# A change to a kernel

A Trainium2 kernel in Tile. Each change is traced through the code before it is run; then its result is given, and at the end why.

## The inputs

From the reference program:

~~~python
D_MODEL = 1024
BATCH = 1
SEQ = 128
DEPTH = 1
DEC_BATCH = 1
DEC_SEQ = 512
PAST_LEN = 128
GRID_W = 64
N_HEADS = 8
HEAD_K = 128
HEAD_V = 128
QK_DIM = N_HEADS * HEAD_K
V_DIM = N_HEADS * HEAD_V
QKV_DIM = 2 * QK_DIM + V_DIM
CHUNK = 64
SHORT_CONV = 5
CONV_DIM = 512
CONV_WIDTH = 31
FF_DIM = ((8 * D_MODEL // 3 + 255) // 256) * 256
IN_DIM = QKV_DIM + V_DIM + 4 * N_HEADS + 2 * CONV_DIM + 2 * D_MODEL
SPLITS = (QKV_DIM, QKV_DIM + V_DIM, QKV_DIM + V_DIM + 4 * N_HEADS,
          QKV_DIM + V_DIM + 4 * N_HEADS + 2 * CONV_DIM)
EPS = 1e-6
kernel_name = "hybrid_deltanet_conformer_diffusion_step"
_first_inputs = setup_inputs
_narrow_inputs = setup_inputs
~~~

The reference program's inputs, by name, type and shape:

~~~text
x_prompt: float32 [1, 128, 1024]
x_sample: float32 [1, 512, 1024]
state_delta: float32 [1, 1, 2, 8, 128, 128]
c: float32 [1, 1024]
c_ctx: float32 [1024]
w_ada: float32 [1, 1024, 6144]
b_ada: float32 [1, 6144]
norm1: float32 [1, 1024]
w_in: float32 [1, 1024, 7200]
conv_qkv: float32 [1, 5, 3072]
a_log: float32 [1, 2, 8]
dt_bias: float32 [1, 2, 8]
norm_o: float32 [1, 128]
w_a_out: float32 [1, 1024, 1024]
conv_dw: float32 [1, 31, 512]
b_dw: float32 [1, 512]
ln_g: float32 [1, 512]
ln_b: float32 [1, 512]
w_b_out: float32 [1, 512, 1024]
w_o: float32 [1, 1024, 1024]
norm2: float32 [1, 1024]
w_gu: float32 [1, 1024, 5632]
w_down: float32 [1, 2816, 1024]
norm_f: float32 [1024]
~~~

## The kernel

This version passes the check below. Parts that the changes do not touch are left out, as marked.

~~~python
import math
from contextlib import ExitStack
from itertools import chain
import concourse.bass as bass
from concourse import mybir
from concourse.masks import make_identity
from concourse._compat import with_exitstack
F32 = mybir.dt.float32
F32R = mybir.dt.float32r
F16 = mybir.dt.float16
I32 = mybir.dt.int32
AF = mybir.ActivationFunctionType
ALU = mybir.AluOpType
PSUM = bass.MemoryType.PSUM
DRAM = bass.MemoryType.DRAM
P = 128
D = 1024
NK = D // P
H = 8
NCH = 5
COLS = 644
HALF = 322
OFF = [0, 130, 258, 386, 514]
SPANS = [(0, 128), (130, 512)]
FF = 2816
NF = FF // P
CW = 31
EPS = 1e-6
NEG = -1.0e30
C_Z, C_AB, C_GLU, C_GATE = 3072, 4096, 4128, 5152
GRP = ((0, 4), (4, 1))
ADA_ORDER = (0, 1, 2, 3)
CONV_RATE = 5
ADA_RATE = 1
PRI_A, PRI_B = 800, 400
def chain_late(make):
    yield from make()
@with_exitstack
def hybrid_step(ctx, tc, I, O, dbg=None):
    nc = tc.nc
    es = ctx.enter_context
    V, S_, G, PE = nc.vector, nc.scalar, nc.gpsimd, nc.tensor
    sb = es(tc.tile_pool(name="sb", bufs=1))
    dr = es(tc.tile_pool(name="dr", bufs=1, space=DRAM))
    ps = es(tc.tile_pool(name="ps", bufs=4, space=PSUM))
    BUFS = {"wr": 2, "wl": 2, "wh": 2, "sub": 3, "H": 4, "K": 4, "Q": 3, "C": 4, "F": 2, "dd": 3, "v2": 3, "S": 1}
    SIZE = {"wr": 1024, "wl": 1024, "wh": 1024, "sub": 1024, "H": 4 * COLS, "K": 4 * COLS,
            "Q": 4 * COLS, "C": 2 + COLS, "F": COLS, "dd": 256, "v2": 512, "S": 512}
    def T_(tag, name, dt=F32, cols=None):
        return sb.tile([P, cols or SIZE[tag]], dt, tag=tag, name=name, bufs=BUFS[tag])
    def const(name, shape, dt=F32):
        return sb.tile(list(shape), dt, name=name, bufs=1)
    def mm_ps():
        return ps.tile([P, 512], F32, tag="mm", name="mm")
    def sm_ps(dt=F32):
        return ps.tile([P, 512], dt, tag="sm", name="sm")
    def g3(ap, a):
        return ap.rearrange("p (a b) -> p a b", a=a)
    def bc(ap, shape):
        return ap.to_broadcast(shape)
    def dump(name, ap):
        if dbg is not None and name in dbg:
            nc.sync.dma_start(out=dbg[name], in_=ap.bitcast(F32) if ap.dtype == F32R else ap)
    def split(hi, lo, x, lo_eng=None):
        S_.activation(hi, x, AF.Copy)
        (lo_eng or V).tensor_tensor(out=lo, in0=x, in1=hi.bitcast(F32), op=ALU.subtract)
    def order(ins, before):
        tc.add_manual_dep(ins.ins, before.ins.name,
                          mybir.DependencyInfo(mybir.DependencyClass.NoSync, mybir.DependencyReason.DATA),
                          reason="order")
    def load_w(src, lo_eng=None, after=None):
        a, b = src.shape[1], src.shape[2]
        n = a * b
        wr = T_("wr", "wr")
        ld = nc.sync.dma_start(out=g3(wr[:, :n], a), in_=src)
        if after is not None:
            order(ld, after)
        wh = T_("wh", "wh", F32R)
        wl = T_("wl", "wl", F32R)
        split(wh[:, :n], wl[:, :n], wr[:, :n], lo_eng or G)
        return g3(wh[:, :n], a), g3(wl[:, :n], a)
    def cols_of(w, c0, n=P):
        return w[:, c0:c0 + n].rearrange("(k p) c -> p k c", p=P)
    def proj(w, xh, xl, nk):
        pp = (mm_ps(), mm_ps())
        wh, wl = w
        for kt in range(nk):
            for j, (a, b) in enumerate(((wh, xh), (wh, xl), (wl, xh))):
                for hf in range(2):
                    PE.matmul(pp[hf][:, :HALF], a[:, kt, :],
                              b[kt // 4][:, kt % 4, hf * HALF:(hf + 1) * HALF],
                              start=(kt == 0 and j == 0), stop=(kt == nk - 1 and j == 2))
        return pp
    def halves(pp, ap):
        for hf in range(2):
            yield pp[hf][:, :HALF], ap[:, hf * HALF:(hf + 1) * HALF]
    def rms_scale(out, ss, n):
        V.tensor_scalar(out=out, in0=ss, scalar1=1.0 / n, scalar2=EPS, op0=ALU.mult, op1=ALU.add)
        G.tensor_tensor(out=out, in0=out, in1=bc(mhalf, list(out.shape)), op=ALU.pow)
    x_rows = [I["x_prompt"][0]] + [I["x_sample"][0, 128 * i:128 * i + 128] for i in range(4)]
    w_in, w_ada = I["w_in"][0], I["w_ada"][0]
    wao, wbo, wo, wgu, wd = (I[k][0] for k in ("w_a_out", "w_b_out", "w_o", "w_gu", "w_down"))
    def load_x(n):
        t = T_("Q", f"x{n}")
        x3 = g3(t[:, :2560], NCH)
        c = slice(512 * n, 512 * n + 512)
        nc.sync.dma_start(out=x3[:, 0, :], in_=I["x_prompt"][0][:, c])
        nc.sync.dma_start(out=x3[:, 1:, :], in_=I["x_sample"][0][:, c].rearrange("(i p) c -> p i c", p=P))
        return x3
    rows = T_("dd", "rows")[:, :P]
    G.memset(rows, 0.0)
    for k, (nm, n) in enumerate((("c_ctx", 8), ("c", 8), ("norm1", 8), ("norm2", 8))):
        src = I[nm] if nm == "c_ctx" else I[nm][0]
        nc.sync.dma_start(out=rows[8 * k:8 * k + 8, :], in_=src.rearrange("(a b) -> a b", b=P))
    nc.sync.dma_start(out=rows[32:64, :], in_=I["b_ada"][0, 2 * D:].rearrange("(a b) -> a b", b=P))
    xs = [load_x(0), load_x(1)]
    ident = const("ident", [P, P])
    make_identity(nc, ident)
    ident16 = const("ident16", [P, P], F16)
    V.tensor_copy(ident16, ident)
    mhalf = const("mhalf", [P, 1])
    G.memset(mhalf, -0.5)
    maskadd = const("maskadd", [P, 2, P])
    off16 = const("off16", [P, 2, P], F16)
    vA = const("colA", [P, 5, 24])
    vB = const("colB", [P, P])
    vC = const("colC", [P, 48])
    modA = const("modA", [P, NK, 2])
    modB = const("modB", [P, NK, 2])
    mod4 = const("mod4", [P, 4, NK, 2])
    mod2B, mod2A = mod4[:, 1], mod4[:, 2]
    sc = const("sc", [P, NK, 32])
    gdr = dr.tile([2, 2, D], F32, name="gdr")
    gcd = dr.tile([2, H, NCH, P], F32, name="gcd")
    ogd = dr.tile([H, P, COLS], F32, name="ogd")
    zd = dr.tile([H, P, COLS], F32, name="zd")
    tgd = dr.tile([2 * NK, P, COLS], F32, name="tgd")
    mad = dr.tile([NK, P, COLS], F32, name="mad")
    ucd = dr.tile([4, P, COLS], F32, name="ucd")
    atd = dr.tile([2, 2, NCH, P, 2, P], F32, name="atd")
    pc = sm_ps()
    PE.transpose(pc[:, :P], rows, ident)
    V.tensor_copy(vC[:, :32], pc[:, :32])
    V.tensor_copy(mod4.rearrange("p a b r -> p (a b) r"), bc(pc[:, 32:64].unsqueeze(2), [P, 32, 2]))
    th = T_("dd", "th")[:, :16]
    S_.activation(th, vC[:, 0:16], AF.Tanh, scale=0.5)
    V.scalar_tensor_tensor(out=th, in0=th, scalar=1.0, in1=vC[:, 0:16], op0=ALU.add, op1=ALU.mult)
    G.memset(sc, 0.0)
    for r in range(2):
        V.tensor_scalar(out=sc[:, :, r], in0=th[:, 8 * r:8 * r + 8], scalar1=0.5, scalar2=None, op0=ALU.mult)
    ss = const("ss", [P, NCH, 2])
    s1 = const("s1", [P, NCH])
    hh = [g3(T_("H", f"hh{q}", F32R), 4) for q in range(2)]
    hl = [g3(T_("H", f"hl{q}", F32R), 4) for q in range(2)]
    xT = [g3(T_("K", f"xT{q}"), 4) for q in range(2)]
    for q in range(2):
        G.memset(xT[q][:, :, 128:130], 0.0)
        G.memset(xT[q][:, :, 642:644], 0.0)
    for n in range(2):
        for i in range(NCH):
            junk = T_("C", "junk")
            S_.activation(junk[:, :512], xs[n][:, i, :], AF.Square, accum_out=ss[:, i, n:n + 1])
    V.tensor_tensor(out=s1, in0=ss[:, :, 0], in1=ss[:, :, 1], op=ALU.add)
    rms_scale(s1, s1, D)
    for n in range(2):
        for i in range(NCH):
            V.tensor_scalar(out=xs[n][:, i, :], in0=xs[n][:, i, :], scalar1=s1[:, i:i + 1], scalar2=None,
                            op0=ALU.mult)
            pt = sm_ps()
            for k in range(4):
                PE.transpose(pt[:, 128 * k:128 * k + 128], xs[n][:, i, 128 * k:128 * k + 128], ident)
            dst = xT[n][:, :, OFF[i]:OFF[i] + P]
            if i % 2 == 0:
                S_.activation(dst, g3(pt, 4), AF.Copy)
            else:
                V.tensor_copy(dst, g3(pt, 4))
    for pr in range(4):
        ws = []
        for j in range(2):
            w = T_("K" if j == 0 else "Q", f"wada{pr}{j}")[:, :2048].rearrange("p (k c) -> p k c", k=NK)
            nc.sync.dma_start(out=w, in_=cols_of(w_ada, 1024 * j + 256 * pr, 256))
            ws.append(w)
        br = T_("dd", "br")[:, :P]
        for g in range(4):
            j, k = g // 2, g % 2
            c0 = 1024 * j + 256 * pr + 128 * k
            nc.sync.dma_start(out=br[32 * g:32 * g + 32, :], in_=I["b_ada"][0, c0:c0 + P].partition_broadcast(32))
        pa = sm_ps()
        for kk in range(NK):
            for g in range(4):
                j, k = g // 2, g % 2
                PE.matmul(pa[32 * g:32 * g + 32, :P], sc[:, kk, :], ws[j][:, kk, 128 * k:128 * k + 128],
                          start=(kk == 0), stop=(kk == NK - 1), tile_position=(0, 32 * g))
        V.tensor_tensor(out=br, in0=pa[:, :P], in1=br, op=ALU.add)
        pt = sm_ps()
        PE.transpose(pt[:, :P], br, ident)
        for k in range(2):
            kt = 2 * pr + k
            V.tensor_copy(modB[:, kt, :], pt[:, 32 * k:32 * k + 2])
            V.tensor_scalar(out=modA[:, kt, :], in0=pt[:, 64 + 32 * k:66 + 32 * k], scalar1=1.0,
                            scalar2=vC[:, 16 + kt:17 + kt], op0=ALU.add, op1=ALU.mult)
            xk = xT[kt // 4][:, kt % 4, :]
            for r, (c0, n) in enumerate(SPANS):
                v = xk[:, c0:c0 + n]
                V.tensor_scalar(out=v, in0=v, scalar1=modA[:, kt, r:r + 1], scalar2=modB[:, kt, r:r + 1],
                                op0=ALU.mult, op1=ALU.add)
            split(hh[kt // 4][:, kt % 4, :], hl[kt // 4][:, kt % 4, :], xk)
    for q in range(2):
        dump(f"h{q}", hh[q])
    wabr = g3(T_("sub", "wabr"), NK)
    G.memset(wabr, 0.0)
    for j in range(2):
        nc.sync.dma_start(out=wabr[:, :, 32 * j:32 * j + 16], in_=cols_of(w_in, C_AB + 16 * j, 16))
    wabh = T_("sub", "wabh", F32R)
    wabl = T_("sub", "wabl", F32R)
    split(wabh, wabl, wabr.rearrange("p a b -> p (a b)"))
    pp = proj((g3(wabh, NK), g3(wabl, NK)), hh, hl, NK)
    abT = T_("F", "abT")
    for s, d in halves(pp, abT):
        S_.activation(d, s, AF.Copy)
    rows2 = T_("dd", "rows2")
    G.memset(rows2[96:128, :P], 0.0)
    nc.sync.dma_start(out=rows2[0:120, :P], in_=I["conv_qkv"][0].rearrange("k (t c) -> (k t) c", c=P))
    nc.sync.dma_start(out=rows2[0:124, P:], in_=I["conv_dw"][0].rearrange("k (t c) -> (k t) c", c=P))
    nc.sync.dma_start(out=rows2[124:128, P:], in_=I["b_dw"][0].rearrange("(a b) -> a b", b=P))
    rows3 = T_("dd", "rows3")[:, :P]
    G.memset(rows3, 0.0)
    nc.sync.dma_start(out=rows3[0:4, :], in_=I["ln_g"][0].rearrange("(a b) -> a b", b=P))
    nc.sync.dma_start(out=rows3[4:8, :], in_=I["ln_b"][0].rearrange("(a b) -> a b", b=P))
    nc.sync.dma_start(out=rows3[8:9, :], in_=I["norm_o"])
    pv = sm_ps()
    PE.transpose(pv[:, 0:128], rows2[:, :P], ident)
    PE.transpose(pv[:, 128:256], rows2[:, P:], ident)
    PE.transpose(pv[:, 256:384], rows3, ident)
    V.tensor_copy(vA.rearrange("p a b -> p (a b)"), pv[:, :120])
    V.tensor_scalar(out=vB[:, 0:124], in0=pv[:, 128:252], scalar1=0.5, scalar2=None, op0=ALU.mult)
    V.tensor_copy(vB[:, 124:128], pv[:, 252:256])
    V.tensor_scalar(out=vC[:, 32:41], in0=pv[:, 256:265], scalar1=0.5, scalar2=None, op0=ALU.mult)
    NY = NCH * 32
    tx = T_("F", "tx")
    dtb = const("dtb", [P, 16])
    nc.sync.dma_start(out=dtb, in_=I["dt_bias"][0].rearrange("a b -> (a b)").partition_broadcast(P))
    ex = tx[:, :NY + 16]
    nc.sync.dma_start(out=ex[:, NY:], in_=I["a_log"][0].rearrange("a b -> (a b)").partition_broadcast(P))
    y = tx[:, 256:256 + NY].rearrange("p (a b c) -> p a b c", a=NCH, b=2)
    yf = tx[:, 256:256 + NY]
    def exact_exp(out, x, tmp):
        n = x.shape[1]
        k, r, u = (tmp[:, j * n:(j + 1) * n] for j in range(3))
        ki = tmp[:, 3 * n:4 * n].bitcast(I32)
        V.tensor_scalar(out=r, in0=x, scalar1=-87.0, scalar2=87.0, op0=ALU.max, op1=ALU.min)
        V.tensor_scalar(out=k, in0=r, scalar1=1.4426950408889634, scalar2=12582912.0, op0=ALU.mult, op1=ALU.add)
        V.tensor_scalar(out=k, in0=k, scalar1=12582912.0, scalar2=None, op0=ALU.subtract)
        V.scalar_tensor_tensor(out=r, in0=k, scalar=-0.693359375, in1=r, op0=ALU.mult, op1=ALU.add)
        V.scalar_tensor_tensor(out=r, in0=k, scalar=2.12194440e-4, in1=r, op0=ALU.mult, op1=ALU.add)
        V.tensor_scalar(out=ki, in0=k, scalar1=127.0, scalar2=8388608.0, op0=ALU.add, op1=ALU.mult)
        V.tensor_scalar(out=u, in0=r, scalar1=1.0 / math.factorial(7), scalar2=None, op0=ALU.mult)
        for j in range(6, 0, -1):
            V.scalar_tensor_tensor(out=u, in0=u, scalar=1.0 / math.factorial(j), in1=r, op0=ALU.add, op1=ALU.mult)
        V.scalar_tensor_tensor(out=out, in0=u, scalar=1.0, in1=ki.bitcast(F32), op0=ALU.add, op1=ALU.mult)
    for c0, cn in GRP:
        pt = g3(sm_ps(), 4)
        for c in range(cn):
            PE.transpose(pt[:, c, :], abT[:, OFF[c0 + c]:OFF[c0 + c] + P], ident)
        V.tensor_tensor(out=y[:, c0:c0 + cn, 0, :], in0=pt[:, :cn, 0:16], in1=bc(dtb.unsqueeze(1), [P, cn, 16]),
                        op=ALU.add)
        V.tensor_scalar(out=y[:, c0:c0 + cn, 1, :], in0=pt[:, :cn, 32:48], scalar1=-1.0, scalar2=None, op0=ALU.mult)
    V.scalar_tensor_tensor(out=ex[:, :NY], in0=yf, scalar=-1.0, in1=yf, op0=ALU.mult, op1=ALU.min)
# ... lines 269 to 272 left out
    V.tensor_scalar(out=u, in0=e, scalar1=2.0, scalar2=None, op0=ALU.add)
    V.reciprocal(out=u, in_=u)
    V.tensor_tensor(out=s, in0=e, in1=u, op=ALU.mult)
    V.tensor_tensor(out=s2, in0=s, in1=s, op=ALU.mult)
    NT = 8
    V.tensor_scalar(out=u, in0=s2, scalar1=1.0 / (2 * NT + 1), scalar2=None, op0=ALU.mult)
    for k in range(NT - 1, 0, -1):
        V.scalar_tensor_tensor(out=u, in0=u, scalar=1.0 / (2 * k + 1), in1=s2, op0=ALU.add, op1=ALU.mult)
    V.scalar_tensor_tensor(out=u, in0=u, scalar=1.0, in1=s, op0=ALU.add, op1=ALU.mult)
    V.tensor_scalar(out=yf, in0=yf, scalar1=0.0, scalar2=None, op0=ALU.max)
    V.scalar_tensor_tensor(out=yf, in0=u, scalar=2.0, in1=yf, op0=ALU.mult, op1=ALU.add)
    gl_ = T_("dd", "gl")
    NG = 2 * H * NCH
    def v4(ap):
        return ap.rearrange("p (d h c) -> p d h c", d=2, h=H)
    g, lb = gl_[:, 0:NG], gl_[:, NG:2 * NG]
    for d in range(2):
        V.scalar_tensor_tensor(out=v4(g)[:, d].rearrange("p h c -> p c h"), in0=y[:, :, 0, 8 * d:8 * d + 8],
                               scalar=-1.0, in1=bc(ex[:, NY + 8 * d:NY + 8 * d + 8].unsqueeze(1), [P, NCH, H]),
                               op0=ALU.mult, op1=ALU.mult)
        V.tensor_scalar(out=v4(lb)[:, d].rearrange("p h c -> p c h"), in0=y[:, :, 1, 8 * d:8 * d + 8],
# ... lines 294 to 301 left out
        G.affine_select(out=tri[:, 0, d, :], in_=tri[:, 0, d, :], pattern=[[sg, P]], compare_op=ALU.is_ge,
                        fill=0.0, base=0, channel_multiplier=-sg)
        G.affine_select(out=tri[:, 1, d, :], in_=tri[:, 1, d, :], pattern=[[-sg, P]], compare_op=ALU.is_gt,
                        fill=0.0, base=0, channel_multiplier=sg)
        G.affine_select(out=tri[:, 2, d, :], in_=tri[:, 2, d, :], pattern=[[0, P]], compare_op=ALU.is_ge,
                        fill=0.0, base=(63 if d == 0 else -64), channel_multiplier=-sg)
        G.affine_select(out=maskadd[:, d, :], in_=maskadd[:, d, :], pattern=[[sg, P]], compare_op=ALU.is_ge,
                        fill=NEG, base=0, channel_multiplier=-sg)
        o4 = off16[:, d, :].rearrange("p (b r) -> p b r", b=4)
        G.affine_select(out=o4, in_=o4, pattern=[[32 * sg, 4], [0, 32]], compare_op=ALU.is_gt, fill=0.0,
                        base=(0 if d == 0 else -31), channel_multiplier=-sg)
    V.tensor_tensor(out=tri[:, 2], in0=tri[:, 0], in1=tri[:, 2], op=ALU.subtract)
    dec = const("dec", [P, 3, NG])
    bcol, neg_eg = const("bcol", [P, NG]), const("neg_eg", [P, NG])
    gc = const("gc", [P, NG])
    pg = sm_ps()
    for d in range(2):
        r = slice(40 * d, 40 * d + 40)
        for k in range(3):
            PE.matmul(pg[:, 80 * k + 40 * d:80 * k + 40 * d + 40], tri[:, k, d, :], g[:, r], start=True, stop=True)
    ones = T_("dd", "ones")[:, :P]
    G.memset(ones, 1.0)
    PE.matmul(pg[:, 240:320], ones, g, start=True, stop=True)
    V.tensor_copy(gc, pg[:, 160:240])
    V.tensor_tensor(out=bcol, in0=lb, in1=gc, op=ALU.subtract)
    V.tensor_copy(dec[:, 0, :], pg[:, 0:80])
    V.tensor_tensor(out=dec[:, 1, :], in0=pg[:, 80:160], in1=lb, op=ALU.add)
    V.tensor_copy(dec[:, 2, :], pg[:, 240:320])
    decf = dec.rearrange("p a b -> p (a b)")
    dtmp = T_("sub", "dtmp")[:, :960]
    exact_exp(decf, decf, dtmp)
    eg, wk, egl = (v4(dec[:, j, :]) for j in range(3))
    V.tensor_scalar(out=neg_eg, in0=dec[:, 0, :], scalar1=-1.0, scalar2=None, op0=ALU.mult)
    neg_eg, bcol = v4(neg_eg), v4(bcol)
    pt = sm_ps()
    PE.transpose(pt[:NG, :P], gc, ident)
    gcr0 = T_("dd", "gcr0")[:, :P]
    V.tensor_copy(gcr0[:NG, :], pt[:NG, :P])
    nc.sync.dma_start(out=gcd.rearrange("d h c i -> (d h c) i"), in_=gcr0[:NG, :])
    dump("gc", gc)
    y32s = [const("y32", [P, 512])]
    L16 = [const(f"L16{i}", [P, 4, P], F16) for i in range(9)]
    XA = [const(f"XA{i}", [P, 4, P], F16) for i in range(5)]
    XB = [const(f"XB{i}", [P, 4, P], F16) for i in range(5)]
    for t in XB:
        G.memset(t, 0.0)
    def proj_in(col, after=None):
        return proj(load_w(cols_of(w_in, col), after=after), hh, hl, NK)
    def conv_silu(pp, ct, out):
        ci = T_("C", "ci")
        G.memset(ci[:, 0:2], 0.0)
        for s, d in halves(pp, ci[:, 2:]):
            S_.activation(d, s, AF.Copy)
        acc = T_("C", "acc")
        n = 642
        for s, d in halves(pp, acc):
            S_.activation(d, s, AF.Copy, scale=vA[:, 2, ct:ct + 1])
        for k in (0, 1, 3, 4):
            V.scalar_tensor_tensor(out=acc[:, :n], in0=ci[:, k:k + n], scalar=vA[:, k, ct:ct + 1],
                                   in1=acc[:, :n], op0=ALU.mult, op1=ALU.add)
        S_.activation(ci[:, :n], acc[:, :n], AF.Tanh, scale=0.5)
        out = acc if out is None else out
        V.scalar_tensor_tensor(out=out[:, :n], in0=ci[:, :n], scalar=1.0, in1=acc[:, :n], op0=ALU.add, op1=ALU.mult)
        return out
    def t_chunks(src, fn):
        for c0, cn in GRP:
            pt = g3(sm_ps(), 4)
            for c in range(cn):
                PE.transpose(pt[:, c, :], src(c0 + c), ident)
            fn(c0, cn, pt[:, :cn, :])
    sj = const("sj", [P, P], F16)
    class Head:
        pass
    def head_qkv(h, T):
        kt_ = T_("K", "K")
        k3 = kt_.rearrange("p (a b) -> p a b", a=4)
        T.q2 = k3[:, 0, :]
        T.kT, T.ktok, T.vtok = (k3[:, j, :640].rearrange("p (c i) -> p c i", c=NCH) for j in (1, 2, 3))
        ssq = sb.tile([P, 2, NCH], F32, tag="ssq", name="ssq", bufs=4)
        T.rn = rn = sb.tile([P, 2, NCH], F32, tag="rn", name="rn", bufs=4)
        got = G.memset(k3[:, 3, 640:], 0.0)
        def take(j, keep):
            def fn(c0, cn, pt):
                for c in range(cn):
                    S_.activation(sj, pt[:, c, :], AF.Square, accum_out=ssq[:, j, c0 + c:c0 + c + 1])
                if keep is not None:
                    S_.activation(keep[:, c0:c0 + cn, :], pt, AF.Copy)
            return fn
        def norm(j):
            V.tensor_scalar(out=rn[:, j], in0=ssq[:, j], scalar1=4 * EPS, scalar2=None, op0=ALU.add)
            G.tensor_tensor(out=rn[:, j], in0=rn[:, j], in1=bc(mhalf, [P, NCH]), op=ALU.pow)
        k2 = conv_silu(proj_in(1024 + 128 * h, got), 8 + h, None)
        flush()
        yield 7.0
        pp = proj_in(128 * h, got)
        t_chunks(lambda c: k2[:, OFF[c]:OFF[c] + P], take(1, T.ktok))
        norm(1)
        V.tensor_tensor(out=T.ktok, in0=T.ktok, in1=bc(rn[:, 1, :].unsqueeze(2), [P, NCH, P]), op=ALU.mult)
        conv_silu(pp, h, T.q2)
        yield 9.0
        pp = proj_in(2048 + 128 * h, got)
        t_chunks(lambda c: T.q2[:, OFF[c]:OFF[c] + P], take(0, None))
        norm(0)
        t_chunks(lambda c: T.ktok[:, c, :],
                 lambda c0, cn, pt: S_.activation(T.kT[:, c0:c0 + cn, :], pt, AF.Copy))
        v2 = conv_silu(pp, 16 + h, None)
        late.append(lambda: t_chunks(
            lambda c: v2[:, OFF[c]:OFF[c] + P],
            lambda c0, cn, pt: S_.activation(T.vtok[:, c0:c0 + cn, :], pt, AF.Copy, scale=0.5)))
        yield 9.0
    late = []
    def flush():
        while late:
            late.pop(0)()
    def v5(t):
        return t[:, :2560].rearrange("p (d h c i) -> p d h c i", d=2, h=2, c=NCH)
    def pair_prep(p, TT, R, ready):
        Bt = T_("Q", "Bt")
        Bn = v5(Bt)
        Bf = Bt[:, :2560].rearrange("p (n i) -> p n i", n=20)
        for j_ in range(2):
            h = 2 * p + j_
            while not ready(h):
                yield 0
            T = TT[j_]
            cs = {}
            for c in range(NCH):
                dd = g3(T_("dd", "dd"), 2)
                cs[c] = dd
                nc.sync.dma_start(out=dd, in_=gcd[:, h, c].partition_broadcast(P))
                G.tensor_tensor(out=dd, in0=dd, in1=maskadd, op=ALU.add)
                for d in range(2):
                    S_.activation(dd[:, d, :], dd[:, d, :], AF.Exp, bias=bcol[:, d, h, c:c + 1])
            for c0 in range(0, NCH, 2):
                pt = g3(sm_ps(), 4)
                cc = range(c0, min(c0 + 2, NCH))
                for c in cc:
                    j = 2 * (c - c0)
                    PE.matmul(pt[:, j, :], T.kT[:, c, :], T.kT[:, c, :], start=True, stop=True)
                    PE.matmul(pt[:, j + 1, :], T.kT[:, c, :], T.q2[:, OFF[c]:OFF[c] + P], start=True, stop=True)
                for c in cc:
                    j = 2 * (c - c0)
                    V.scalar_tensor_tensor(out=Bn[:, :, j_, c, :], in0=bc(pt[:, j:j + 1, :], [P, 2, P]), scalar=-1.0,
                                           in1=cs[c], op0=ALU.mult, op1=ALU.mult)
                    V.tensor_tensor(out=cs[c], in0=bc(pt[:, j + 1:j + 2, :], [P, 2, P]), in1=cs[c], op=ALU.mult)
                    nc.sync.dma_start(out=atd[p % 2, :, c, :, j_, :].rearrange("d p i -> p d i"), in_=cs[c])
            for d in range(2):
                v = Bn[:, d, j_]
                G.affine_select(out=v, in_=v, pattern=[[0, NCH], [1, P]], compare_op=ALU.not_equal, fill=-1.0,
                                base=0, channel_multiplier=-1)
            yield 12.0
        Cc = T_("sub", "Cc").rearrange("p (n c) -> p n c", n=32)
        G.memset(Cc[:, 20:, :], 0.0)
        for b in range(4):
            r = slice(32 * b, 32 * b + 32)
            S_.activation(Cc[r, 0:10, :], Bf[r, 0:10, 32 * b:32 * b + 32], AF.Copy)
            V.transpose(out=Cc[r, 10:20, :], in_=Bf[r, 10:20, 32 * b:32 * b + 32])
        M = T_("sub", "M").rearrange("p (n c) -> p n c", n=32)
        V.transpose(out=M, in_=Cc.rearrange("p n c -> p c n"))
        Xf = T_("sub", "X")
        X = Xf.rearrange("p (n c) -> p n c", n=32)
        G.affine_select(out=X, in_=M, pattern=[[1, 32], [-1, 32]], compare_op=ALU.is_gt, fill=0.0, base=0,
                        channel_multiplier=0)
        tmp = sb.tile([P, 256], F32, tag="stmp", name="stmp", bufs=1)
        for j in range(1, 31):
            n = 31 - j
            t = tmp[:, :n * j].rearrange("p (r c) -> p r c", r=n)
            (V if p < 2 else G).tensor_tensor(out=t, in0=bc(M[:, j + 1:, j:j + 1], [P, n, j]), in1=bc(X[:, j:j + 1, 0:j], [P, n, j]),
                            op=ALU.mult)
            (V if p < 2 else G).tensor_tensor(out=X[:, j + 1:, 0:j], in0=X[:, j + 1:, 0:j], in1=t, op=ALU.add)
        G.memset(Xf[:, 0:1024:33], 1.0)
        T1 = T_("sub", "T1").rearrange("p (n c) -> p n c", n=32)
        T2 = T_("sub", "T2").rearrange("p (n c) -> p n c", n=32)
        V.transpose(out=T1, in_=X.rearrange("p r c -> p c r"))
        V.transpose(out=T2, in_=X)
        R.Bt, R.Bn, R.T1, R.T2 = Bt, Bn, T1, T2
        yield 25.0
    def pair_inverse(R):
        Bt, Bn, T1, T2 = R.Bt, R.Bn, R.T1, R.T2
        groups = [((0, 4, k % 2, 4 * (k // 2)),) for k in range(4)] + [((0, 2, 0, 8), (2, 2, 1, 8))]
        for k, parts in enumerate(groups):
            G.memset(XA[k], 0.0)
            for o, cnt, d, n0 in parts:
                n0 += 10 * d
                for b in range(4):
                    r = slice(32 * b, 32 * b + 32)
                    for dst, src in ((XA[k], T1 if d == 0 else T2), (XB[k], T2 if d == 0 else T1)):
                        S_.activation(dst[r, o:o + cnt, 32 * b:32 * b + 32],
# ... lines 490 to 492 left out
        def invert(k):
# ... lines 494 to 496 left out
            if k < 4:
# ... lines 498 to 500 left out
                def v(t):
                    return t
            else:
                B4, off = Bd[:, :, 8:10, :], off16.unsqueeze(2)
                shape = [P, 2, 2, P]
                def v(t):
                    return t.rearrange("p (a b) i -> p a b i", a=2)
            blocks = [B4[:, j, :] if k < 4 else B4[:, j // 2, j % 2, :] for j in range(4)]
            G.tensor_tensor(out=v(ct), in0=B4, in1=bc(off, shape), op=ALU.mult)
            yield
            def mm4(lhs, rhs):
                pt = g3(sm_ps(), 4)
                for j in range(4):
                    PE.matmul(pt[:, j, :], lhs[j], rhs[:, j, :], start=True, stop=True)
                return pt
            def l4(t):
                return [t[:, j, :] for j in range(4)]
            S_.activation(a, mm4(l4(ct), xa), AF.Copy)
            S_.activation(atr, mm4(l4(xa), ct), AF.Copy)
# ... lines 520 to 524 left out
            yield
            ptr = g3(sm_ps(F16), 4)
            for j in range(4):
                PE.transpose(ptr[:, j, :], yt[:, j, :], ident16)
            y32 = g3(y32s[k % 2], 4)
            S_.activation(y32, ptr, AF.Copy)
# ... lines 531 to 542 left out
    def pair_scan(p, TT, R):
        Y1 = R.Y1
        R.oacc = oacc = sb.tile([P, 2, NCH, P], F32, tag="oacc", name="oacc", bufs=1)
        S = None
        seen = set()
        DJ = [(d, j) for d in range(2) for j in range(2)]
        def q4(ap):
            return ap.rearrange("p (d j i) -> p d j i", d=2, j=2)
        for step in range(NCH):
# ... lines 552 to 556 left out
            if step == 1:
                S = q4(T_("S", "S"))
# ... lines 559 to 617 left out
    def pair_out(p, TT, R):
        oacc = R.oacc
        so = sb.tile([P, 3, 2, NCH], F32, tag="so", name="so", bufs=2)
# ... lines 621 to 625 left out
        V.tensor_tensor(out=fo, in0=cq, in1=cq, op=ALU.mult)
        V.tensor_tensor(out=fo, in0=fo, in1=sso, op=ALU.mult)
        V.tensor_scalar(out=fo, in0=fo, scalar1=1.0 / 128, scalar2=EPS, op0=ALU.mult, op1=ALU.add)
        G.tensor_tensor(out=fo, in0=fo, in1=bc(mhalf.unsqueeze(2), [P, 2, NCH]), op=ALU.pow)
        V.tensor_tensor(out=fo, in0=fo, in1=cq, op=ALU.mult)
# ... lines 631 to 652 left out
    def og_tiles():
        oh.append(g3(T_("K", "oh", F32R), 4))
        ol.append(g3(T_("K", "ol", F32R), 4))
    def og_split(h, t):
        split(oh[h // 4][:, h % 4, :], ol[h // 4][:, h % 4, :], t)
    def og_load(h):
        t = T_("sub", "og")[:, :COLS]
        nc.sync.dma_start(out=t, in_=ogd[h])
        og_split(h, t)
    def tap(k, t4):
        return vB[:, 4 * k + t4:4 * k + t4 + 1]
    def glu(t4):
        conv_some(1000)
        u = T_("F", "u")
        tu = T_("C", "tu")[:, :COLS]
        for s, d in halves(proj_in(C_GLU + 512 + 128 * t4), tu):
            S_.activation(d, s, AF.Tanh, scale=0.5)
        yield 7.0
        for hf, (s, d) in enumerate(halves(proj_in(C_GLU + 128 * t4), u)):
            V.scalar_tensor_tensor(out=d, in0=tu[:, hf * HALF:(hf + 1) * HALF], scalar=1.0, in1=s,
                                   op0=ALU.add, op1=ALU.mult)
        conv_q.append(glu_conv(t4, u))
        yield 7.0
    def glu_conv(t4, u):
        acc = T_("F", "uacc")
        V.tensor_scalar(out=acc, in0=u, scalar1=tap(15, t4), scalar2=vB[:, 124 + t4:125 + t4],
                        op0=ALU.mult, op1=ALU.add)
# ... lines 680 to 698 left out
    def conv_some(n):
        while n > 0 and conv_q:
            if next(conv_q[0], 0) is None:
                n -= 1
            else:
                conv_q.pop(0)
    def gate_z(h):
        pz = proj_in(C_Z + 128 * h)
        t = T_("C", "tz")[:, :COLS]
        for s, d in halves(pz, t):
            S_.activation(d, s, AF.Tanh, scale=0.5)
        for s, d in halves(pz, t):
            V.scalar_tensor_tensor(out=d, in0=d, scalar=1.0, in1=s, op0=ALU.add, op1=ALU.mult)
        nc.sync.dma_start(out=zd[h], in_=t)
        yield 7.0
    def gate_m(m):
        t = T_("C", "tgt")[:, :COLS]
        for s, d in halves(proj_in(C_GATE + 128 * m), t):
            S_.activation(d, s, AF.Tanh, scale=0.5)
        nc.sync.dma_start(out=tgd[m], in_=t)
        yield 7.0
    def ada_parts():
        for cb in ADA_ORDER:
            for kt in range(NK):
                w = T_("wr", "wada")
                c0 = 2048 + 1024 * cb
                nc.sync.dma_start(out=w, in_=w_ada[128 * kt:128 * kt + 128, c0:c0 + 1024])
                pa = mm_ps()
                for cc in range(NK):
                    PE.matmul(pa[:, 2 * cc:2 * cc + 2], w[:, 128 * cc:128 * cc + 128], sc[:, kt, 0:2],
                              start=True, stop=True)
                V.tensor_tensor(out=mod4[:, cb], in0=mod4[:, cb], in1=g3(pa[:, :16], NK), op=ALU.add)
                yield
            if cb == 2:
                V.scalar_tensor_tensor(out=mod4[:, 2], in0=mod4[:, 2], scalar=1.0,
                                       in1=bc(vC[:, 24:32].unsqueeze(2), [P, NK, 2]), op0=ALU.add, op1=ALU.mult)
            if cb in (0, 3):
                pt = mm_ps()
                PE.transpose(pt[:16, :P], mod4[:, cb].rearrange("p a b -> p (a b)"), ident)
                gr = T_("dd", "gr")[:16, :P]
                V.tensor_copy(gr, pt[:16, :P])
                nc.sync.dma_start(out=gdr[cb // 3].rearrange("r (c p) -> c r p", p=P), in_=gr)
    def ada_some(n):
        for _ in range(n):
            next(ada, None)
    ada = ada_parts()
    def conv_branch():
        conv_some(1000)
        uc = g3(T_("H", "uc"), 4)
        for t4 in range(4):
            nc.sync.dma_start(out=uc[:, t4, :], in_=ucd[t4])
        for i in range(NCH):
            pt = mm_ps()
            for t4 in range(4):
                PE.transpose(pt[:, 128 * t4:128 * t4 + 128], uc[:, t4, OFF[i]:OFF[i] + P], ident)
            st = sb.tile([P, 10], F32, tag="st", name="st", bufs=2)
            V.bn_stats(out=st[:, 0:6], in_=pt)
            V.bn_aggr(out=st[:, 6:8], in_=st[:, 0:6])
            V.tensor_scalar(out=st[:, 8:9], in0=st[:, 7:8], scalar1=EPS, scalar2=None, op0=ALU.add)
            G.tensor_tensor(out=st[:, 8:9], in0=st[:, 8:9], in1=mhalf, op=ALU.pow)
            z = T_("C", "zn")[:, :512]
            V.tensor_scalar(out=z, in0=pt, scalar1=st[:, 6:7], scalar2=st[:, 8:9], op0=ALU.subtract, op1=ALU.mult)
            p2 = mm_ps()
            for t4 in range(4):
                PE.transpose(p2[:, 128 * t4:128 * t4 + 128], z[:, 128 * t4:128 * t4 + 128], ident)
            for t4 in range(4):
                S_.activation(uc[:, t4, OFF[i]:OFF[i] + P], p2[:, 128 * t4:128 * t4 + 128], AF.Identity,
                              scale=vC[:, 32 + t4:33 + t4], bias=vC[:, 36 + t4:37 + t4])
            yield 1.5
        G.memset(uc[:, :, 128:130], 0.0)
        G.memset(uc[:, :, 642:644], 0.0)
        sh = [g3(T_("H", "sh", F32R), 4)]
        sl = [g3(T_("H", "sl", F32R), 4)]
        for t4 in range(4):
            t = T_("F", "tsw")
            S_.activation(t, uc[:, t4, :], AF.Tanh)
            V.scalar_tensor_tensor(out=t, in0=t, scalar=1.0, in1=uc[:, t4, :], op0=ALU.add, op1=ALU.mult)
            split(sh[0][:, t4, :], sl[0][:, t4, :], t)
        dump("sconv", sh[0])
        yield 4.0
        for m in range(NK):
            tb = T_("F", "tb")
            nc.sync.dma_start(out=tb, in_=tgd[NK + m])
            for s, d in halves(proj(load_w(cols_of(wbo, 128 * m)), sh, sl, 4), tb):
                V.scalar_tensor_tensor(out=d, in0=d, scalar=1.0, in1=s, op0=ALU.add, op1=ALU.mult)
            nc.sync.dma_start(out=tgd[NK + m], in_=tb)
            yield 4.0
    def merge_first():
        for m in range(NK):
            ta = T_("F", "ta")
            nc.sync.dma_start(out=ta, in_=tgd[m])
            for s, d in halves(proj(load_w(cols_of(wao[:512], 128 * m)), oh, ol, 4), ta):
                V.scalar_tensor_tensor(out=d, in0=d, scalar=1.0, in1=s, op0=ALU.add, op1=ALU.mult)
            nc.sync.dma_start(out=mad[m], in_=ta)
            yield 4.0
    aux = T_("Q", "aux")
    aux_at = aux[:, :512]
    y32s.append(aux[:, 512:1024])
    L16 += [aux[:, 1024 + 256 * k:1280 + 256 * k].bitcast(F16).rearrange("p (a b) -> p a b", a=4) for k in range(6)]
    TT = [Head() for _ in range(H)]
# ... lines 799 to 803 left out
    def with_priority(gen, off):
        while True:
            with tc.high_priority(offset=off):
                w = next(gen, None)
            if w is None:
                return
            yield w
    def scans():
        for p in range(4):
            T2 = TT[2 * p:2 * p + 2]
            while ("inverse", p) not in done:
                yield 0
            yield from with_priority(pair_scan(p, T2, Rs[p]), PRI_A)
            done.add(("scan", p))
            yield from with_priority(pair_out(p, T2, Rs[p]), PRI_A)
            done.add(("out", p))
    def gather():
        while ("out", 1) not in done or ("scan", 2) not in done:
            yield 0
        og_tiles()
# ... lines 824 to 826 left out
        done.add("first")
        while ("out", 2) not in done or len(oh) < 2:
            yield 0
        for h in (4, 5):
            og_load(h)
            yield 2.0
    def preps():
        for p in range(4):
            while p >= 2 and ("scan", p - 2) not in done:
                yield 0
            yield from with_priority(pair_prep(p, TT[2 * p:2 * p + 2], Rs[p], lambda h: ("head", h) in done), PRI_B)
            done.add(("prep", p))
    def inverses():
        for p in range(4):
            while ("prep", p) not in done:
                yield 0
            yield from with_priority(pair_inverse(Rs[p]), PRI_B)
            done.add(("inverse", p))
    def gated(gen):
        while "first" not in done:
            yield 0
        yield from gen
    def both(a, b):
        for w in a:
            yield w
            w = next(b, None)
            if w is not None:
                yield w
        yield from b
    def mains():
        for p in range(4):
            while p >= 2 and ("scan", p - 2) not in done:
                w = next(fill, None)
                flush()
                if w is not None:
                    conv_some(CONV_RATE)
                    ada_some(ADA_RATE)
                yield w or 0
            for j in range(2):
                for w in head_qkv(2 * p + j, TT[2 * p + j]):
                    conv_some(CONV_RATE)
                    if p >= 2:
                        ada_some(ADA_RATE)
                    yield w
                done.add(("head", 2 * p + j))
            flush()
        tail = both(conv_branch(), gated(merge_first()))
        for w in chain(fill, tail):
            conv_some(CONV_RATE)
            ada_some(ADA_RATE)
            yield w
        ada_some(100)
    live = [[g(), 0.0] for g in (scans, inverses, preps, gather, mains)]
    while live:
        st = min(live, key=lambda t: t[1])
        w = next(st[0], None)
        if w is None:
            live.remove(st)
        elif w > 0:
            st[1] += w
        else:
            st[1] = min(t[1] for t in live if t is not st) + 0.01
    mh = [g3(T_("H", f"mh{q}", F32R), 4) for q in range(2)]
    ml = [g3(T_("H", f"ml{q}", F32R), 4) for q in range(2)]
    for m in range(NK):
        ta, tb = T_("C", "ta")[:, :COLS], T_("F", "tb")
        nc.sync.dma_start(out=ta, in_=tgd[m])
        nc.sync.dma_start(out=tb, in_=tgd[NK + m])
        tc2 = T_("sub", "tc")[:, :COLS]
        nc.sync.dma_start(out=tc2, in_=mad[m])
        for s, d in halves(proj(load_w(cols_of(wao[512:], 128 * m)), oh[1:], ol[1:], 4), ta):
            V.scalar_tensor_tensor(out=d, in0=d, scalar=1.0, in1=s, op0=ALU.add, op1=ALU.mult)
        G.tensor_tensor(out=tb, in0=tb, in1=tc2, op=ALU.add)
        V.tensor_tensor(out=ta, in0=ta, in1=tb, op=ALU.add)
# ... lines 901 to 905 left out
    for r in range(2):
        nc.sync.dma_start(out=g1b[:, r, :], in_=gdr[0, r].partition_broadcast(P))
    V.tensor_scalar(out=g1b, in0=g1b, scalar1=0.5, scalar2=None, op0=ALU.mult)
    h2h = [g3(T_("K", f"h2h{q}", F32R), 4) for q in range(2)]
# ... lines 910 to 913 left out
    def acc_ps():
        return [sm_ps() if i < 4 else mm_ps() for i in range(NCH)]
    def tok_proj(w, row0, nk, n, xh, xl, done, tail, lo_eng=None):
        acc = acc_ps()
        ng = (nk + 1) // 2
        ws = {}
        def mms(i, q):
            c = slice(OFF[i], OFF[i] + P)
            wh, wl = ws[q]
            for k2 in range(wh.shape[1]):
                kt = 2 * q + k2
                for j, (a, b) in enumerate(((xh, wh), (xh, wl), (xl, wh))):
                    PE.matmul(acc[i], a[kt // 4][:, kt % 4, c], b[:, k2, :], start=(kt == 0 and j == 0),
                              stop=(kt == nk - 1 and j == 2))
        for q in range(ng):
            r0 = row0 + 256 * q
            r1 = min(r0 + 256, row0 + 128 * nk)
            ws[q] = load_w(w[r0:r1, 512 * n:512 * n + 512].rearrange("(k p) c -> p k c", p=P), lo_eng)
            if q < ng - tail:
                for i in range(NCH):
# ... lines 934 to 938 left out
    def residual(gb_, n, i, pt):
        t = T_("C", "tr")[:, :512]
        xv = x1[n][:, i, :]
        V.tensor_tensor(out=t, in0=pt, in1=gb_[:, 0 if i == 0 else 1, 512 * n:512 * n + 512], op=ALU.mult)
        V.tensor_tensor(out=xv, in0=xv, in1=t, op=ALU.add)
        return t, xv
    def sumsq(t, xv, n, i):
        S_.activation(t, xv, AF.Square, accum_out=ss[:, i, n:n + 1])
        if n == 1:
            s = s1[:, i:i + 1]
            V.tensor_tensor(out=s, in0=ss[:, i, 0:1], in1=ss[:, i, 1:2], op=ALU.add)
            rms_scale(s, s, D)
# ... lines 951 to 1018 left out
_INS = ["x_prompt", "x_sample", "state_delta", "c", "c_ctx", "w_ada", "b_ada", "norm1", "w_in",
        "conv_qkv", "a_log", "dt_bias", "norm_o", "w_a_out", "conv_dw", "b_dw", "ln_g", "ln_b",
        "w_b_out", "w_o", "norm2", "w_gu", "w_down", "norm_f"]
_OUTS = {"y_prompt": (1, 128, 1024), "y_sample": (1, 512, 1024),
         "new_state_delta": (1, 1, 2, 8, 128, 128)}
def kernel(**inputs):
# ... lines 1025 to 1030 left out
    for name in _INS:
        a = np.ascontiguousarray(inputs[name])
        arrays["in_" + name] = a
        ins[name] = nc.dram_tensor("in_" + name, a.shape, mybir.dt.from_np(a.dtype), kind="ExternalInput").ap()
    for name, shape in _OUTS.items():
        outs[name] = nc.dram_tensor("out_" + name, shape, F32, kind="ExternalOutput").ap()
# ... lines 1037 to 1041 left out
~~~

## The check

Each version is built for the chip and then run in the instruction-level simulator with its race detector on. The run must end, and the outputs must be finite and agree with the reference within bounds. A version can fail by a data race, a semaphore race, a deadlock, NaN or inf, wrong values, a read of memory that it has not written, or a refusal by the build. The simulator fills memory that was never written with NaN and refuses most reads of bytes that still belong to an earlier tile. Tile gives a tile its slot at its first write; tiles of one tag take their slots in the order in which the code first writes them, while other ready work may be reordered; a deadlock over slots is found when the kernel is built. The race detector takes semaphore waits and drains, with what follows from them, as order. Queue order serves between TensorE's matmuls and transposes, except in the row-tile case below; on another engine it does not order a compute instruction's write after an earlier compute instruction's read, whatever the distance. It also counts as data races, when nothing orders them, two engines on one PSUM bank and 32-partition quadrant, reads included; two matmuls from different row tiles of one tiling mode into one bank and quadrant; and two Pool instructions in which different Q7 cores both read or both write the same 16 partitions, the cores being counted from each operand's start partition. A wait on an engine's compute instruction covers its earlier compute instructions. Most reads of SBUF or PSUM bytes last written under another tensor's name are refused, padding included.

## Change 1, to the kernel above

~~~diff
--- before.py
+++ after.py
@@ -29,9 +29,8 @@
 NEG = -1.0e30
 C_Z, C_AB, C_GLU, C_GATE = 3072, 4096, 4128, 5152
 GRP = ((0, 4), (4, 1))
-ADA_ORDER = (0, 1, 2, 3)
 CONV_RATE = 5
-ADA_RATE = 1
+ADA_FROM = 16
 PRI_A, PRI_B = 800, 400
 def chain_late(make):
     yield from make()
@@ -112,7 +111,6 @@
     for k, (nm, n) in enumerate((("c_ctx", 8), ("c", 8), ("norm1", 8), ("norm2", 8))):
         src = I[nm] if nm == "c_ctx" else I[nm][0]
         nc.sync.dma_start(out=rows[8 * k:8 * k + 8, :], in_=src.rearrange("(a b) -> a b", b=P))
-    nc.sync.dma_start(out=rows[32:64, :], in_=I["b_ada"][0, 2 * D:].rearrange("(a b) -> a b", b=P))
     xs = [load_x(0), load_x(1)]
     ident = const("ident", [P, P])
     make_identity(nc, ident)
@@ -127,9 +125,15 @@
     vC = const("colC", [P, 48])
     modA = const("modA", [P, NK, 2])
     modB = const("modB", [P, NK, 2])
-    mod4 = const("mod4", [P, 4, NK, 2])
-    mod2B, mod2A = mod4[:, 1], mod4[:, 2]
-    sc = const("sc", [P, NK, 32])
+    mod2A = const("mod2A", [P, NK, 2])
+    mod2B = const("mod2B", [P, NK, 2])
+    acc4 = const("acc4", [P, P])
+    G.memset(acc4, 0.0)
+    for g in range(4):
+        for r in range(2):
+            nc.sync.dma_start(out=acc4[32 * g + r:32 * g + r + 16:2, :],
+                              in_=I["b_ada"][0, 2 * D:].rearrange("(b g p) -> g b p", g=4, p=P)[g])
+    sc = const("sc", [P, NK, 46])
     gdr = dr.tile([2, 2, D], F32, name="gdr")
     gcd = dr.tile([2, H, NCH, P], F32, name="gcd")
     ogd = dr.tile([H, P, COLS], F32, name="ogd")
@@ -141,13 +145,12 @@
     pc = sm_ps()
     PE.transpose(pc[:, :P], rows, ident)
     V.tensor_copy(vC[:, :32], pc[:, :32])
-    V.tensor_copy(mod4.rearrange("p a b r -> p (a b) r"), bc(pc[:, 32:64].unsqueeze(2), [P, 32, 2]))
     th = T_("dd", "th")[:, :16]
     S_.activation(th, vC[:, 0:16], AF.Tanh, scale=0.5)
     V.scalar_tensor_tensor(out=th, in0=th, scalar=1.0, in1=vC[:, 0:16], op0=ALU.add, op1=ALU.mult)
     G.memset(sc, 0.0)
     for r in range(2):
-        V.tensor_scalar(out=sc[:, :, r], in0=th[:, 8 * r:8 * r + 8], scalar1=0.5, scalar2=None, op0=ALU.mult)
+        V.tensor_scalar(out=sc[:, :, 14 + r], in0=th[:, 8 * r:8 * r + 8], scalar1=0.5, scalar2=None, op0=ALU.mult)
     ss = const("ss", [P, NCH, 2])
     s1 = const("s1", [P, NCH])
     hh = [g3(T_("H", f"hh{q}", F32R), 4) for q in range(2)]
@@ -189,7 +192,7 @@
         for kk in range(NK):
             for g in range(4):
                 j, k = g // 2, g % 2
-                PE.matmul(pa[32 * g:32 * g + 32, :P], sc[:, kk, :], ws[j][:, kk, 128 * k:128 * k + 128],
+                PE.matmul(pa[32 * g:32 * g + 32, :P], sc[:, kk, 14:46], ws[j][:, kk, 128 * k:128 * k + 128],
                           start=(kk == 0), stop=(kk == NK - 1), tile_position=(0, 32 * g))
         V.tensor_tensor(out=br, in0=pa[:, :P], in1=br, op=ALU.add)
         pt = sm_ps()
@@ -346,7 +349,23 @@
     for t in XB:
         G.memset(t, 0.0)
     def proj_in(col, after=None):
-        return proj(load_w(cols_of(w_in, col), after=after), hh, hl, NK)
+        pp = proj(load_w(cols_of(w_in, col), after=after), hh, hl, NK)
+        units.append(col)
+        if ada_todo and len(units) > ADA_FROM:
+            ada_part(pp[1])
+        return pp
+    units, ada_todo = [], [(cb, kt) for cb in range(4) for kt in range(NK)]
+    def ada_part(pp):
+        cb, kt = ada_todo.pop(0)
+        w = T_("wr", "wada")
+        nc.sync.dma_start(out=w, in_=w_ada[128 * kt:128 * kt + 128, 2 * D + D * cb:3 * D + D * cb])
+        pa = pp[:, 384:512]
+        for g in range(4):
+            for bb in range(2):
+                c, o = 128 * (4 * bb + g), 14 - 2 * (2 * cb + bb)
+                PE.matmul(pa[32 * g:32 * g + 32, :], sc[:, kt, o:o + 32], w[:, c:c + P],
+                          start=(bb == 0), stop=(bb == 1), tile_position=(0, 32 * g))
+        V.tensor_tensor(out=acc4, in0=acc4, in1=pa, op=ALU.add)
     def conv_silu(pp, ct, out):
         ci = T_("C", "ci")
         G.memset(ci[:, 0:2], 0.0)
@@ -462,7 +481,7 @@
         X = Xf.rearrange("p (n c) -> p n c", n=32)
         G.affine_select(out=X, in_=M, pattern=[[1, 32], [-1, 32]], compare_op=ALU.is_gt, fill=0.0, base=0,
                         channel_multiplier=0)
-        tmp = sb.tile([P, 256], F32, tag="stmp", name="stmp", bufs=1)
+        tmp = T_("dd", "stmp")
         for j in range(1, 31):
             n = 31 - j
             t = tmp[:, :n * j].rearrange("p (r c) -> p r c", r=n)
@@ -717,31 +736,23 @@
             S_.activation(d, s, AF.Tanh, scale=0.5)
         nc.sync.dma_start(out=tgd[m], in_=t)
         yield 7.0
-    def ada_parts():
-        for cb in ADA_ORDER:
-            for kt in range(NK):
-                w = T_("wr", "wada")
-                c0 = 2048 + 1024 * cb
-                nc.sync.dma_start(out=w, in_=w_ada[128 * kt:128 * kt + 128, c0:c0 + 1024])
-                pa = mm_ps()
-                for cc in range(NK):
-                    PE.matmul(pa[:, 2 * cc:2 * cc + 2], w[:, 128 * cc:128 * cc + 128], sc[:, kt, 0:2],
-                              start=True, stop=True)
-                V.tensor_tensor(out=mod4[:, cb], in0=mod4[:, cb], in1=g3(pa[:, :16], NK), op=ALU.add)
-                yield
-            if cb == 2:
-                V.scalar_tensor_tensor(out=mod4[:, 2], in0=mod4[:, 2], scalar=1.0,
-                                       in1=bc(vC[:, 24:32].unsqueeze(2), [P, NK, 2]), op0=ALU.add, op1=ALU.mult)
-            if cb in (0, 3):
-                pt = mm_ps()
-                PE.transpose(pt[:16, :P], mod4[:, cb].rearrange("p a b -> p (a b)"), ident)
-                gr = T_("dd", "gr")[:16, :P]
-                V.tensor_copy(gr, pt[:16, :P])
-                nc.sync.dma_start(out=gdr[cb // 3].rearrange("r (c p) -> c r p", p=P), in_=gr)
-    def ada_some(n):
-        for _ in range(n):
-            next(ada, None)
-    ada = ada_parts()
+    def ada_end():
+        while ada_todo:
+            pa = mm_ps()
+            ada_part(pa)
+        pt = sm_ps()
+        PE.transpose(pt[:, :P], acc4, ident)
+        p4 = pt[:, :P].rearrange("p (g b r) -> p b g r", g=4, r=2)
+        V.tensor_copy(mod2B.rearrange("p (b g) r -> p b g r", b=2), p4[:, 2:4])
+        V.scalar_tensor_tensor(out=mod2A.rearrange("p (b g) r -> p b g r", b=2), in0=p4[:, 4:6], scalar=1.0,
+                               in1=bc(vC[:, 24:32].rearrange("p (b g) -> p b g", b=2).unsqueeze(3), [P, 2, 4, 2]),
+                               op0=ALU.add, op1=ALU.mult)
+        for k in range(2):
+            for r in range(2):
+                for g in range(4):
+                    r0 = 32 * g + 12 * k + r
+                    nc.sync.dma_start(out=gdr[k, r].rearrange("(b g p) -> g b p", g=4, p=P)[g],
+                                      in_=acc4[r0:r0 + 3:2, :])
     def conv_branch():
         conv_some(1000)
         uc = g3(T_("H", "uc"), 4)
@@ -860,22 +871,18 @@
                 flush()
                 if w is not None:
                     conv_some(CONV_RATE)
-                    ada_some(ADA_RATE)
                 yield w or 0
             for j in range(2):
                 for w in head_qkv(2 * p + j, TT[2 * p + j]):
                     conv_some(CONV_RATE)
-                    if p >= 2:
-                        ada_some(ADA_RATE)
                     yield w
                 done.add(("head", 2 * p + j))
             flush()
         tail = both(conv_branch(), gated(merge_first()))
         for w in chain(fill, tail):
             conv_some(CONV_RATE)
-            ada_some(ADA_RATE)
             yield w
-        ada_some(100)
+        ada_end()
     live = [[g(), 0.0] for g in (scans, inverses, preps, gather, mains)]
     while live:
         st = min(live, key=lambda t: t[1])
~~~

### Trace

1. The diff, hunk by hunk.
 - Constants: `ADA_ORDER` and `ADA_RATE` go; `ADA_FROM = 16` comes.
 - The DMA of `b_ada` into `rows[32:64]` goes.
 - `mod4` becomes `mod2A`, `mod2B` and `acc4` [128,128]. `acc4` gets a memset and 8 DMAs. `sc` widens from 32 to 46 columns.
 - The PSUM-to-`mod4` copy goes; the live values of `sc` move to columns 14 and 15.
 - The first ada stage reads `sc[:, kk, 14:46]`.
 - `proj_in` counts units and calls `ada_part(pp[1])`, using tag "wr", PSUM columns 384:512 and `acc4`.
 - `stmp` moves from its own tag to "dd" (3 slots).
 - `ada_parts` and `ada_some` become `ada_end`: a transpose in "sm", two V instructions and 16 DMAs into `gdr`.
 - The calls in `mains` change.

2. Initial bias. The source is 4096 elements seen as b=8, g=4, p=128. For g=0, r=0 the rows are 0:16:2, so 8 rows; for g=3, r=1 they are 97:113:2, also 8 rows, ending at 111. Row 32g+2b+r holds the elements at 512b+128g. Each side is [8,128]. The partition step of 2 sits in dim 0 of a DMA, the only dim from which the Trainium skill lets a DMA take partitions. The one-row rule there is for compute engines, and no compute operand here has such a step. The memset on Pool precedes these DMAs on the same tile, so the tracked write-after-write dependency orders them, and rows 16 to 31 of each quadrant hold zeros.

3. Does anything lose its input in `rows`? `G.memset(rows, 0.0)` covers all of it, and `vC[:, :32]` copies only columns 0:32. Columns 24:32 remain norm2.

4. `sc`. The values sit at columns 14 and 15. The first stage's slice 14:46 puts them at local 0 and 1, so `pt[:, 32 * k:32 * k + 2]` still matches. In `ada_part`, with b = 2cb+bb, o = 14-2b:
 - cb=0, bb=0: o=14, output rows 0 and 1.
 - cb=1, bb=1 (b=3): o=8, output rows 6 and 7.
 - cb=3, bb=1 (b=7): o=0, output rows 14 and 15; the slice is 0:32.
 The largest end is 46. The other stationary columns are zeros from `G.memset(sc, 0.0)`.

5. Accumulation in the shared bank. Quadrant g takes `start` at bb=0 and adds at bb=1. Could that start erase the projection? It clears bits over the bank and the written quadrant, not data. The projection's last matmul (kt=7, j=2) is earlier in TensorE order, and no later matmul adds to columns 0:322. Quadrant 1's start does not clear quadrant 0's bits. All matmuls have K=128, so the tiles differ by column only, not by row. Weight columns c = 128(4bb+g) reach at most 1024, within `wada`. The operands are F32 on both sides.

6. Could ScalarE reading `pp[1][:, :322]` collide with V reading `pp[1][:, 384:512]`? They touch the same bank and all four quadrants, so unordered this would be a conflict. Both are slices of one `mm` tile, and bank-level tracking serializes any same-bank pair of two engines within a tensor. The PE writes precede both readers in the trace and get the same treatment. The slot is released only after all accessors, the V add included. That add has one PSUM input, and its other operands are in SBUF.

7. Slots of "wr". Per unit the writes come as `wr`, then `wada`, over two slots. The load's slot is released by the two split instructions, `wada`'s by 8 matmuls. Those need `sc` and the `pp[1]` already held, never a later "wr" tile. The `after=got` edge applies to the projection load, and the memset `got` is traced before it, so no edge points backwards. In "mm", `ada_part` takes no extra slot inside `proj_in`; a head's pair stays at two banks of four.

8. Unit count. Heads give 24 projections and the four `glu` calls would give 8; `fill`'s definition is left out. Unit 17 is the first with an ada part. If every helper is used once, `gate_z` adds 8 and `gate_m` 16: 56 units, 40 slots for 32 parts. Should fewer run, `while ada_todo` in `ada_end` finishes the list, so the values do not depend on the hidden lines. `pop(0)` is guarded in both places.

9. `stmp` in "dd". The size is [128,256] and the largest n*j is 15*16 = 240. Can it wait on itself? The five `cs` tiles of the last head finish in code before it: the last accessors are the `atd` DMAs. Between the first write at j=1 and the last read at j=30 there is no yield, so no other generator takes "dd" inside its life. Its inputs M and X are written before it, and T1 and T2 come after it without its needing them. A foreign tile held across a yield could matter, and `pair_scan` is partly left out; if it held all three slots across a yield, the `cs` requests would be exposed as well, but the lines are not visible and settle nothing. For p >= 2 Pool writes it; the reuse of the slot across engines is a tile release, which Tile semaphores cover. Within an iteration the written range is the read range, so no stale bytes are read.

10. `ada_end`. The transposed columns are 32g+2b+r; `(g b r)` with g=4, r=2 gives b=16. `p4[:, 2:4]` is cb=1 and `p4[:, 4:6]` is cb=2. Output index 4bb+g matches weight column 128(4bb+g). In `mod2A`, in0 is [128,2,4,2] with free steps 2, 32, 1, and in1 is broadcast over r: three free dims. The passing `off16.unsqueeze(2)` operand, with steps that do not merge, also has three, and the skill gives the two-tensor layout as three 3-D patterns. The formula (value+1)*norm2 equals the former one, since the bias is in `acc4` from the start.

11. `gdr`. For k=0, r0=32g+r picks rows b=0 and 1; for k=1, r0=32g+12+r picks b=6 and 7, which is cb=3. The largest r0 is 109, with rows 109 and 111. The destination `[g]` is [2,128]. The 16 DMAs cover all 2*2*1024 elements. `ada_end` is traced in `mains`, before `gdr[0, r]` is read into `g1b`, so the DRAM dependency is recorded.

12. Removed names. No printed line still reads `mod4`, `ada_some` or `ada`. `units` and `ada_todo` are bound before the first `proj_in`. Space: `mod4` -256, `mod2A` and `mod2B` +128, `acc4` +512, `sc` +448 and `stmp` -1024 bytes: the sum shrinks by 192 bytes before padding.

13. Weighing. The index arithmetic agrees at first, middle and last trips, and the accumulation bits hold. The riskiest new access is the V read of `pp[1][:, 384:512]` beside ScalarE's read of the same bank; the shared tile allocated in `pp = (mm_ps(), mm_ps())` closes it. What remains is "dd" use in the hidden part of `pair_scan`, and how the build takes the 3-dim `scalar_tensor_tensor`. The forecast is a pass.

Verdict before the run: it passes the check (chance of passing: 80 in 100).

### Result

The version was refused by the build.

~~~text
AssertionError: scalar_tensor_tensor: in0 lowers to [[512, 128], [2, 2], [32, 4], [1, 2]], which has 3 free dimensions of more than one element; the compiler back end takes at most two besides the partition dimension (contiguous dimensions merge: slice or rearrange the operand so that they do, or issue one scalar_tensor_tensor per outer index) (the compiler back end: "ScalarTensorTensor instruction requires 2D or 3D inputs")
  line 1045, in kernel: hybrid_step(tc, ins, outs)
  line 889, in hybrid_step: w = next(st[0], None)
  line 885, in mains: ada_end()
  line 747, in ada_end: V.scalar_tensor_tensor(out=mod2A.rearrange("p (b g) r -> p b g r", b=2), in0=p4[:, 4:6], scalar=1.0,
~~~

## Why change 1 failed

Another version passed the same check. Against the failing version:

~~~diff
--- before.py
+++ after.py
@@ -743,10 +743,12 @@
         pt = sm_ps()
         PE.transpose(pt[:, :P], acc4, ident)
         p4 = pt[:, :P].rearrange("p (g b r) -> p b g r", g=4, r=2)
-        V.tensor_copy(mod2B.rearrange("p (b g) r -> p b g r", b=2), p4[:, 2:4])
-        V.scalar_tensor_tensor(out=mod2A.rearrange("p (b g) r -> p b g r", b=2), in0=p4[:, 4:6], scalar=1.0,
-                               in1=bc(vC[:, 24:32].rearrange("p (b g) -> p b g", b=2).unsqueeze(3), [P, 2, 4, 2]),
-                               op0=ALU.add, op1=ALU.mult)
+        for b in range(2):
+            c = slice(4 * b, 4 * b + 4)
+            V.tensor_copy(mod2B[:, c, :], p4[:, 2 + b])
+            V.scalar_tensor_tensor(out=mod2A[:, c, :], in0=p4[:, 4 + b], scalar=1.0,
+                                   in1=bc(vC[:, 24 + 4 * b:28 + 4 * b].unsqueeze(2), [P, 4, 2]),
+                                   op0=ALU.add, op1=ALU.mult)
         for k in range(2):
             for r in range(2):
                 for g in range(4):
~~~

`p4` is a view of the transpose result under `"p (g b r) -> p b g r"` with g=4, r=2, so its 128 columns are taken apart with b=16: b steps 2, g steps 32, r steps 1. `p4[:, 4:6]` keeps two b, four g and two r. The pair (g, r) cannot merge, because two elements of step 1 end at 2, not at 32. The pair (b, g) cannot merge either, because four steps of 32 make 128, not 2. The message prints this pattern as `[[512, 128], [2, 2], [32, 4], [1, 2]]`: three free dimensions of more than one element, where `scalar_tensor_tensor` takes at most two. The deciding rule is given by the message.

The other operands are not at fault by the same arithmetic. `mod2A` is contiguous and merges to 16 elements. In `in1`, b (step 4) and g (step 1, count 4) merge to 8, leaving two with the broadcast.

The lines `for b in range(2)` and `in0=p4[:, 4 + b]` cure it: b becomes an index, and the operand keeps `[32, 4], [1, 2]`. The values and their places are unchanged. The `tensor_copy` with `p4[:, 2:4]` has the same three dimensions and was traced just before without a refusal; its split was not needed for this message.

On a chip. The build refuses this version, so no program exists and nothing reaches a chip.

The trace in hindsight. Step 10 went wrong. It counted correctly, "in0 is [128,2,4,2] with free steps 2, 32, 1", and then closed on "The passing `off16.unsqueeze(2)` operand" and on "three 3-D patterns". The first belongs to `G.tensor_tensor`, a different instruction. The second is the Trainium skill's layout `s3s3d3_tt`, which it says has no immediate, while this call passes `scalar=1.0`; it could not be the layout used. The limit was carried over unchecked.

The printed code offered a better comparison. The visible `scalar_tensor_tensor` calls, such as the one on `mod4[:, 2]` that this change removes, or `bc(pt[:, j:j + 1, :], [P, 2, P])`, need no more than two free dimensions.

Step 10 also said of `in1` "three free dims"; after merging it has two. Step 13 listed this very instruction as a remaining doubt and still forecast a pass. The counts of rows, columns and bytes in steps 2, 4, 11 and 12 hold on recount.

To carry over. When a change gives `scalar_tensor_tensor` a rearranged view, merge the contiguous dimensions of each operand and count what is left: more than two free dimensions is refused. An operand accepted by `tensor_tensor` or `tensor_copy` does not show that this instruction takes it.
